# Transformer block with forgetting and differential attention, gated merge and normalized output

A Trainium2 kernel in raw Bass, and a series of changes to it. Each change is traced through the code, then its result is given.

The kernel streams the weights tile by tile through a four-slot ring, `w_raw`, `w_hi` and `w_lo`: the sync engine loads a slot, the scalar engine (for tile 0 the vector engine) writes the high part and the vector engine subtracts to get the low part. The tensor engine multiplies the scaled input, split in the same way into `hT_hi` and `hT_lo`, by these tiles and accumulates in the PSUM banks `Z`, while the work of the attention heads is interleaved between the weight tiles. The scalar and vector engines move finished banks to SBUF, the merged heads go back through transposes, and the last loops add the residual and normalize the output. All order between engines comes from counting semaphores: `raw_loaded`, `hi_ready`, `lo_ready` and `w_used` for the ring, `evac` for the banks, and one semaphore per stage for the heads. Tile 0 is loaded in two halves, with `first_half` counting the first DMA and a copy, so that the first matmuls can start early.

## The inputs

The reference program's inputs, by name, type and shape:

~~~text
x: float32 [1, 256, 2048]
g_norm: float32 [1, 2048]
w_in: float32 [1, 2048, 12296]
lambda_q1: float32 [1, 64]
lambda_k1: float32 [1, 64]
lambda_q2: float32 [1, 64]
lambda_k2: float32 [1, 64]
g_subln: float32 [1, 128]
b_forget: float32 [1, 8]
w_proj_a: float32 [1, 1024, 2048]
w_proj_b: float32 [1, 1024, 2048]
w_out: float32 [1, 2048, 2048]
g_final: float32 [2048]
~~~

## The kernel

This version passes the check below. Parts that the changes do not touch are left out, as marked.

~~~python
import math
import numpy as np
import concourse.bass as bass
from concourse import mybir
from contextlib import ExitStack
P = 128
D_MODEL = 2048
SEQ = 256
M_TILES = SEQ // P
KT = D_MODEL // P
HEADS = 8
HD = 128
QK = 64
WIDTH = 1024
ROPE_HALF = 8
EPS = 1e-6
NEG = -3.0e38
LAM_INIT = 0.8 - 0.6 * math.exp(-0.3 * 0)
CHUNK = 512
RING = 4
TILES = 8
Z_SLOTS = 3
FL_COLS = 2 * HD + HEADS
SLOT = 4 * FL_COLS
FL_COL = 8 * WIDTH
MERGE_COL = FL_COL + HEADS
N_HEADS = 2 * HEADS
MERGE, PROJ, OUT = N_HEADS, N_HEADS + 8, N_HEADS + 12
C_ZERO, C_MASK, C_TRI, C_IDENT, C_ONE = 0, P, 2 * P, 3 * P, 4 * P
C_COS, C_SIN, C_BF, C_GS, C_LAM = 5 * P, 5 * P + 16, 5 * P + 32, 5 * P + 40, 5 * P + 41
C_ALL = C_LAM + 4 * QK
def fill_of(c):
    return c if c < 2 else c + 1
def build(nc, x, xT, g_cols, consts_in, w_main, w_fl, g_final, out):
    fp32 = mybir.dt.float32
    fp32r = mybir.dt.float32r
    ALU = mybir.AluOpType
    ACT = mybir.ActivationFunctionType
    AX = mybir.AxisListType
    x_v = x[0].rearrange("(m p) n -> p m n", p=P)
    out_v = out[0].rearrange("(m p) n -> p m n", p=P)
    c_rows_dram = nc.dram_tensor("c_rows_dram", [HEADS, SEQ], fp32, kind="Internal").ap()
    ctx = ExitStack()
    with ctx:
        def sb(name, shape, dt=fp32):
            return ctx.enter_context(nc.sbuf_tensor(name, shape, dt))
        def bank(name):
            return ctx.enter_context(nc.psum_tensor(name, [P, 512], fp32))
        def sem(name):
            return ctx.enter_context(nc.semaphore(name))
        w_raw = sb("w_raw", [P, RING, SLOT])
        w_hi = sb("w_hi", [P, RING, SLOT], fp32r)
        w_lo = sb("w_lo", [P, RING, SLOT], fp32r)
        hT_hi = sb("hT_hi", [P, KT, SEQ], fp32r)
        hT_lo = sb("hT_lo", [P, KT, SEQ], fp32r)
        oT_hi = sb("oT_hi", [P, N_HEADS, SEQ], fp32r)
        oT_lo = sb("oT_lo", [P, N_HEADS, SEQ], fp32r)
        x_sb = sb("x_sb", [P, M_TILES * D_MODEL])
        gates = sb("gates", [P, M_TILES, 2 * D_MODEL])
        z_sb = sb("z_sb", [P, Z_SLOTS, M_TILES, CHUNK])
        rows = sb("rows", [P, HEADS * SEQ])
        consts = sb("consts", [P, C_ALL])
        g_col = sb("g_col", [P, KT])
        o_scale = sb("o_scale", [P, 2])
        lam_tmp = sb("lam_tmp", [P, 2, QK])
        lam_dot = sb("lam_dot", [P, 2])
        lam_exp = sb("lam_exp", [P, 2])
        neg_half = sb("neg_half", [P, M_TILES])
        neg_lam = sb("neg_lam", [P, 1])
        x_ssq = sb("x_ssq", [P, SEQ])
        ms = sb("ms", [P, M_TILES])
        rstd = sb("rstd", [P, M_TILES])
        half_rstd = sb("half_rstd", [P, M_TILES])
        fl = sb("fl", [P, M_TILES, HEADS])
        fl_abs = sb("fl_abs", [P, M_TILES, HEADS])
        log_f = sb("log_f", [P, M_TILES, HEADS])
        c_nat = sb("c_nat", [P, M_TILES, HEADS])
        c_neg = sb("c_neg", [HEADS, SEQ])
        qkT_hi = sb("qkT_hi", [P, 4 * P], fp32r)
        qkT_lo = sb("qkT_lo", [P, 4 * P], fp32r)
        bias = sb("bias", [P, 3 * P])
        rope_t = sb("rope_t", [P, 4, M_TILES, 4, ROPE_HALF])
        probs = sb("probs", [P, 2, 3 * P])
        table_probe = sb("table_probe", [P, 1])
        warm = sb("warm", [P, 3 * P])
        row_max = sb("row_max", [P, 4])
        neg_max = sb("neg_max", [P, 4])
        sums = sb("sums", [P, 4])
        inv = sb("inv", [P, 4])
        pT = sb("pT", [P, 3 * P])
        gate_tanh = sb("gate_tanh", [P, M_TILES, HD])
        gate = sb("gate", [P, M_TILES, HD])
        o_square = sb("o_square", [P, M_TILES, HD])
        og = sb("og", [P, M_TILES, HD])
        o_ssq = sb("o_ssq", [P, M_TILES])
        o_ms = sb("o_ms", [P, M_TILES])
        o_rstd = sb("o_rstd", [P, M_TILES])
        y_ssq = sb("y_ssq", [P, M_TILES, 5])
        y_part = sb("y_part", [P, M_TILES])
        zero_mask = consts[:, C_ZERO:C_ZERO + 2 * P]
        mask = consts[:, C_MASK:C_MASK + P]
        tri = consts[:, C_TRI:C_TRI + P]
        ident = consts[:, C_IDENT:C_IDENT + P]
        ones = consts[:, C_ONE:C_ONE + P]
        cos = consts[:, C_COS:C_COS + 16].rearrange("p (m c) -> p m c", m=M_TILES)
        sin = consts[:, C_SIN:C_SIN + 16].rearrange("p (m c) -> p m c", m=M_TILES)
        b_row = consts[:, C_BF:C_BF + HEADS]
        g_sub = consts[:, C_GS:C_GS + 1]
        lam_in = consts[:, C_LAM:C_LAM + 4 * QK].rearrange("p (i d) -> p i d", i=4)
        xT_sb = x_sb[:].rearrange("p (k n) -> p k n", k=KT)
        x_res = x_sb[:].rearrange("p (m n) -> p m n", m=M_TILES)
        x_sq = gates[:, 0, :].rearrange("p (k n) -> p k n", k=KT)
        m_a = z_sb[:, 0]
        m_b = z_sb[:, 1]
# ... lines 115 to 119 left out
        Z = [bank(f"Z{i}") for i in range(4)]
        A, B, C, Dk = bank("A"), bank("B"), bank("C"), bank("Dk")
        LAST = ((0, slice(3 * CHUNK, 4 * CHUNK), Z[0]),
                (1, slice(3 * CHUNK, 7 * CHUNK // 2), Z[1]), (1, slice(7 * CHUNK // 2, 4 * CHUNK), A))
        ACT_OUT, DVE_OUT, LAST_OUT = slice(0, 3 * CHUNK // 2), slice(3 * CHUNK // 2, 3 * CHUNK), slice(3 * CHUNK, 4 * CHUNK)
        raw_loaded = [sem(f"raw_loaded{i}") for i in range(RING)]
        first_half = sem("first_half")
        hi_ready, lo_ready, w_used = sem("hi_ready"), sem("lo_ready"), sem("w_used")
        evac = [sem("evac0"), sem("evac1")]
        x_loaded = [sem(f"x_loaded{i}") for i in range(TILES)]
        g_loaded, consts_loaded = sem("g_loaded"), sem("consts_loaded")
        warm_ready = sem("warm_ready")
        xh_ready, xl_ready, x_squared, x_summed = sem("xh_ready"), sem("xl_ready"), sem("x_squared"), sem("x_summed")
        ms_done, ms_ready, rstd_ready = sem("ms_done"), sem("ms_ready"), sem("rstd_ready")
        half_ready, pool_const = sem("half_ready"), sem("pool_const")
# ... lines 135 to 152 left out
        def width(t):
            return SLOT if 8 <= t < 12 else 2 * CHUNK
        def raw_count(t):
            return 16 * (t // RING + 1)
        def k_view(buf, t, k, n):
            return buf[:, t % RING, 0:k * n].rearrange("p (k n) -> p k n", k=k)
        block = ctx.enter_context(nc.Block())
        @block.sync
        def _(sp):
            def load(t):
                if t >= RING:
                    sp.wait_ge(lo_ready, t - RING + 1)
                src = w_fl[t - 8] if 8 <= t < 12 else w_main[t if t < 8 else t - 4]
                sp.dma_start(w_raw[:, t % RING, 0:width(t)], src).then_inc(raw_loaded[t % RING], 16)
            for t in range(TILES):
                sp.dma_start(xT_sb[:, 2 * t:2 * t + 2, :], xT[:, 2 * t:2 * t + 2, :]).then_inc(x_loaded[t], 16)
                if t == 0:
                    sp.dma_start(w_raw[:, 0, 0:CHUNK], w_main[0][:, 0:CHUNK]).then_inc(first_half, 16)
                    sp.dma_start(w_raw[:, 0, CHUNK:2 * CHUNK], w_main[0][:, CHUNK:2 * CHUNK]).then_inc(raw_loaded[0], 16)
                else:
                    load(t)
# ... lines 174 to 186 left out
        def _(pe):
            def split_product(acc, a_hi, a_lo, b_hi, b_lo, first, last):
                pe.matmul(acc, a_hi, b_hi, start=first, stop=False)
                pe.matmul(acc, a_hi, b_lo, start=False, stop=False)
                return pe.matmul(acc, a_lo, b_hi, start=False, stop=last)
            def tile(t, pair, stat_hi, stat_lo, k0, ks, n, first, last):
                pe.wait_ge(hi_ready, t + 1)
                pe.wait_ge(lo_ready, t + 1)
                hi, lo = k_view(w_hi, t, ks, n), k_view(w_lo, t, ks, n)
                for kk in range(ks):
                    for m in range(M_TILES):
                        tok = slice(m * P, (m + 1) * P)
                        mm = split_product(Z[2 * pair + m][:, 0:n], stat_hi[:, k0 + kk, tok], stat_lo[:, k0 + kk, tok],
                                           hi[:, kk], lo[:, kk], first and kk == 0, last and kk == ks - 1)
                mm.then_inc(w_used, 1)
            def banks_free(fill):
                pe.wait_ge(evac[0], fill - 1)
                pe.wait_ge(evac[1], fill - 1)
            def z_tile(c, j):
                tile(8 * c + j, fill_of(c) % 2, hT_hi, hT_lo, 2 * j, 2, CHUNK, j == 0, j == TILES - 1)
# ... lines 207 to 219 left out
            def scores(h):
# ... lines 221 to 224 left out
                for i in range(maps):
                    part = slice(0, P) if maps == 1 else slice(i * QK, (i + 1) * QK)
                    S = (B, C)[i]
                    split_product(S[:, 0:P], qkT_hi[part, 0:P], qkT_lo[part, 0:P],
# ... lines 229 to 232 left out
            def prob_transposes(h):
                if h < HEADS:
                    pe.wait_ge(exp_done, h + 1)
                else:
                    pe.wait_ge(probs_ready, h - HEADS + 1)
                for b in range(3):
                    mm = pe.transpose(Dk[:, b * P:(b + 1) * P], probs[:, 0, b * P:(b + 1) * P], ident)
                mm.then_inc(pT_done, 1)
            def values(h):
                pe.wait_ge(pT_ready, h + 1)
                if h + 1 < N_HEADS:
                    pe.wait_ge(qkT_ready, h + 2)
                for b, (q, k) in enumerate(((0, 0), (1, 0), (1, 1))):
                    mm = pe.matmul(A[:, q * P:(q + 1) * P], pT[:, b * P:(b + 1) * P],
                                   z_sb[:, h % Z_SLOTS, k, 2 * HD:3 * HD], start=b < 2, stop=b != 1)
                mm.then_inc(o_done, 1)
            def gated_transposes(h):
                pe.wait_ge(og_ready, h + 1)
                if h + 1 < N_HEADS:
                    pe.wait_ge(max_ready, h + 2)
                for m in range(M_TILES):
                    mm = pe.transpose(C[:, m * P:(m + 1) * P], og[:, m, :], ident)
                mm.then_inc(oT_done, 1)
            def merged_transposes(n):
                pe.wait_ge(m_ready, n + 1)
                for i in range(4):
                    for m in range(M_TILES):
                        mm = pe.transpose((A, B)[i // 2][:, (2 * (i % 2) + m) * P:(2 * (i % 2) + m + 1) * P],
                                          m_a[:, m, i * P:(i + 1) * P], ident)
                mm.then_inc(mT_done, 1)
            def attention(c, j):
                if j == 1:
                    if 0 <= c - 4 < N_HEADS:
                        gated_transposes(c - 4)
                    if 0 <= c - 3 < N_HEADS:
                        prob_transposes(c - 3)
                    if 0 <= c - 2 < N_HEADS:
                        head_transposes(c - 2)
                if j == 5:
                    if 0 <= c - 3 < N_HEADS:
                        values(c - 3)
                    if 0 <= c - 2 < N_HEADS:
                        scores(c - 2)
            pe.wait_ge(warm_ready, 1)
            for _ in range(3):
                pe.matmul(Dk[:, 0:3 * P], warm[:, 0:P], warm[:], start=True, stop=True)
            for j in range(TILES):
                hi, lo = k_view(w_hi, j, 2, CHUNK), k_view(w_lo, j, 2, CHUNK)
                for part, (x_part, w_part) in enumerate(((hT_hi, hi), (hT_lo, hi), (hT_hi, lo))):
                    for kk in range(2):
                        if part == 0:
                            pe.wait_ge(xh_ready, 2 * j + kk + 1)
                            if j == 0 and kk == 0:
                                pe.wait_ge(first_half, 17)
                            else:
                                pe.wait_ge(hi_ready, j + 1)
                        if part == 1:
                            pe.wait_ge(xl_ready, 2 * j + kk + 1)
                        if part == 2 and kk == 0:
                            pe.wait_ge(lo_ready, j + 1)
                        for m in range(M_TILES):
                            mm = pe.matmul(Z[m][:], x_part[:, 2 * j + kk, m * P:(m + 1) * P], w_part[:, kk],
                                           start=(j == 0 and part == 0 and kk == 0),
                                           stop=(j == TILES - 1 and part == 2 and kk == 1))
                mm.then_inc(w_used, 1)
            for j in range(4):
                tile(8 + j, 1, hT_hi, hT_lo, 4 * j, 4, FL_COLS, j == 0, j == 3)
                if j == 0:
                    pe.wait_ge(x_summed, 1)
                    pe.wait_ge(consts_loaded, 16)
                    for m in range(M_TILES):
                        mm = pe.matmul(A[:, m:m + 1], x_ssq[:, m * P:(m + 1) * P], ones[:, 0:1], start=True, stop=True)
                    mm.then_inc(ms_done, 1)
            banks_free(2)
            for j in range(4):
                tile(12 + j, 0, hT_hi, hT_lo, 4 * j, 4, 2 * HD, j == 0, j == 3)
            for c in range(2, PROJ):
                banks_free(fill_of(c))
                for j in range(TILES):
                    z_tile(c, j)
                    if c == 2 and j == 0:
                        pe.wait_ge(log_f_ready, 1)
                        pe.matmul(B[:, 0:HEADS], tri, log_f[:, 0, :], start=True, stop=True)
                        pe.matmul(B[:, HEADS:2 * HEADS], ones, log_f[:, 0, :], start=True, stop=False)
                        pe.matmul(B[:, HEADS:2 * HEADS], tri, log_f[:, 1, :], start=False, stop=True).then_inc(c_done, 1)
                    if c == 2 and j == 1:
                        pe.wait_ge(c_nat_ready, 1)
                        for m in range(M_TILES):
                            mm = pe.matmul(C[0:HEADS, m * P:(m + 1) * P], c_nat[:, m, :], ident, start=True, stop=True)
                        mm.then_inc(cT_done, 1)
                    if c == 2 and j == 5:
                        pe.wait_ge(c_neg_ready, 1)
                    attention(c, j)
            for n in range(4):
                for j in range(TILES):
                    branch = j // 4
                    if j % 4 == 0:
                        banks_free(25 + 2 * n + branch)
                    if n == 0 and j < 4:
                        pe.wait_ge(oT_lo_ready, HEADS + 2 * j + 2)
                    tile(8 * (PROJ + n) + j, 1 - branch, oT_hi, oT_lo, (HEADS if j < 4 else 0) + 2 * (j % 4), 2, CHUNK,
                         j % 4 == 0, j % 4 == 3)
                    if j == 1 and n > 0:
                        merged_transposes(n - 1)
            for n in range(3):
                banks_free(33 + n)
                for j in range(TILES):
                    if n == 0:
                        pe.wait_ge(mT_lo_ready, j + 1)
                    tile(8 * (OUT + n) + j, (33 + n) % 2, hT_hi, hT_lo, 2 * j, 2, CHUNK, j == 0, j == TILES - 1)
                    if n == 0 and j == 1:
                        merged_transposes(3)
            banks_free(36)
            for part, (m, y_cols, acc) in enumerate(LAST):
                tok = slice(m * P, (m + 1) * P)
                n = y_cols.stop - y_cols.start
                cols = slice(y_cols.start - 3 * CHUNK, y_cols.stop - 3 * CHUNK)
                for j in range(TILES):
                    t = 8 * (OUT + 3) + j
                    if part == 0:
                        pe.wait_ge(hi_ready, t + 1)
                        pe.wait_ge(lo_ready, t + 1)
                    hi, lo = (last_hi[:, j], last_lo[:, j]) if j < 4 else (k_view(w_hi, t, 2, CHUNK), k_view(w_lo, t, 2, CHUNK))
                    for kk in range(2):
                        k = 2 * j + kk
                        mm = split_product(acc[:, 0:n], hT_hi[:, k, tok], hT_lo[:, k, tok], hi[:, kk, cols],
                                           lo[:, kk, cols], k == 0, k == KT - 1)
                mm.then_inc(w_used, 1)
        @block.scalar
        def _(act):
            def split(t):
                if t >= RING:
                    act.wait_ge(w_used, t - RING + 1)
                act.wait_ge(raw_loaded[t % RING], raw_count(t))
                n = width(t)
                act.activation(w_hi[:, t % RING, 0:n], w_raw[:, t % RING, 0:n], ACT.Copy).then_inc(hi_ready, 1)
            def evacuate(c):
                act.wait_ge(w_used, 8 * c + 8)
                act.activation(z_sb[:, c % Z_SLOTS, 0], Z[2 * (fill_of(c) % 2)][:], ACT.Copy,
                               scale=rstd[:, 0:1]).then_inc(evac[0], 1)
            def x_part(j):
                act.wait_ge(x_loaded[j], 16)
                for kk in range(2):
                    k = 2 * j + kk
                    act.activation(hT_hi[:, k, :], xT_sb[:, k, :], ACT.Copy, scale=g_col[:, k:k + 1]).then_inc(xh_ready, 1)
            act.dma_start(g_col[:], g_cols).then_inc(g_loaded, 16)
            act.wait_ge(warm_ready, 1)
            act.activation(table_probe[:], warm[:, 0:1], ACT.Copy)
            act.wait_ge(g_loaded, 16)
            x_part(0)
            act.wait_ge(hi_ready, 1)
            for j in range(1, TILES):
                x_part(j)
                split(j)
            for j in range(TILES):
                act.activation(x_sq[:, 2 * j:2 * j + 2, :], xT_sb[:, 2 * j:2 * j + 2, :], ACT.Square,
                               scale=D_MODEL ** -0.5).then_inc(x_squared, 1)
                if j < 4:
                    split(8 + j)
            act.wait_ge(rstd_ready, 1)
            evacuate(0)
            split(12)
            act.wait_ge(w_used, 12)
            act.wait_ge(fl_ready, 1)
            act.activation(z_sb[:, 1, 0, 0:2 * HD], Z[2][:, 0:2 * HD], ACT.Copy, scale=rstd[:, 0:1]).then_inc(evac[0], 1)
            split(13)
            act.activation(fl_abs[:], fl[:], ACT.Abs).then_inc(act_step, 1)
            act.wait_ge(act_step, 1)
            act.activation(fl_abs[:], fl_abs[:], ACT.Exp, scale=-1.0).then_inc(act_step, 1)
            act.wait_ge(act_step, 2)
            act.activation(fl_abs[:], fl_abs[:], ACT.Ln, bias=1.0).then_inc(softplus_ready, 1)
            split(14)
            act.wait_ge(lam_dots, 2)
            act.activation(lam_exp[:], lam_dot[:], ACT.Exp).then_inc(lam_exps, 1)
            split(15)
            for t in range(16, 20):
                split(t)
            act.wait_ge(w_used, 16)
            act.activation(z_sb[:, 1, 0, 2 * HD:4 * HD], Z[0][:, 0:2 * HD], ACT.Copy, scale=rstd[:, 0:1]).then_inc(evac[0], 1)
            def head_qkT(h):
                act.wait_ge(qkT_done, h + 1)
                act.activation(qkT_hi[:], A[:], ACT.Copy).then_inc(qkT_hi_ready, 1)
            def head_pT(h):
                act.wait_ge(pT_done, h + 1)
                act.activation(pT[:], Dk[:, 0:3 * P], ACT.Copy).then_inc(pT_ready, 1)
            def tanh(h):
                act.wait_ge(evac[1], fill_of(h) + 1)
                act.wait_ge(evac[0], fill_of(h) + 1)
                act.activation(gate_tanh[:], z_sb[:, h % Z_SLOTS, :, 3 * HD:4 * HD], ACT.Tanh, scale=0.5).then_inc(tanh_ready, 1)
            def exps(h):
                act.wait_ge(max_ready, h + 1)
                maps, scale = (1, HD ** -0.5) if h < HEADS else (2, QK ** -0.5)
                for i in range(maps):
                    act.activation(probs[:, i, 0:P], probs[:, i, 0:P], ACT.Exp, bias=neg_max[:, 2 * i:2 * i + 1],
                                   scale=scale, accum_out=sums[:, 2 * i:2 * i + 1])
                    ins = act.activation(probs[:, i, P:3 * P], probs[:, i, P:3 * P], ACT.Exp,
                                         bias=neg_max[:, 2 * i + 1:2 * i + 2], scale=scale,
                                         accum_out=sums[:, 2 * i + 1:2 * i + 2])
                ins.then_inc(exp_done, 1)
            def out_square(h):
                act.wait_ge(o_done, h + 1)
                for m in range(M_TILES):
                    ins = act.activation(o_square[:, m, :], A[:, m * P:(m + 1) * P], ACT.Square,
                                         accum_out=o_ssq[:, m:m + 1])
                ins.then_inc(o_squared, 1)
            def gated_hi(h):
                branch = h // HEADS
                act.wait_ge(oT_done, h + 1)
                act.wait_ge(scale_ready, 1)
                act.activation(oT_hi[:, h, :], C[:, 0:SEQ], ACT.Copy, scale=o_scale[:, branch:branch + 1]).then_inc(oT_hi_ready, 1)
            def merge_tanh(c):
                act.wait_ge(w_used, 8 * c + 8)
                cols = slice((c - MERGE) * CHUNK, (c - MERGE + 1) * CHUNK)
                for m in range(M_TILES):
                    act.activation(gates[:, m, cols], Z[2 * (fill_of(c) % 2) + m][:], ACT.Tanh,
                                   scale=half_rstd[:, m:m + 1]).then_inc(evac[m], 1)
# ... lines 449 to 471 left out
            def merged_hi(n):
                act.wait_ge(mT_done, n + 1)
                for b in range(2):
                    act.activation(hT_hi[:, 4 * n + 2 * b:4 * n + 2 * b + 2, :], (A, B)[b][:].rearrange("p (a n) -> p a n", a=2),
                                   ACT.Copy, scale=0.5).then_inc(mT_hi_ready, 1)
            def square(m, piece, cols, residuals):
                act.wait_ge(evac[m], residuals)
                act.activation(square_out[:, m, 0:cols.stop - cols.start], y_sb[:, m, cols], ACT.Square, scale=D_MODEL ** -0.5,
                               accum_out=y_ssq[:, m, piece:piece + 1]).then_inc(y_squared, 1)
            for n in range(4):
                for j in range(TILES):
                    if j == 2 and n > 0:
                        merged_hi(n - 1)
                    split(8 * (PROJ + n) + j + RING)
            for n in range(3):
                for j in range(TILES):
                    if n == 0 and j == 2:
                        merged_hi(3)
                    t = 8 * (OUT + n) + j + RING
                    if n == 2 and j >= 4:
                        act.wait_ge(raw_loaded[t % RING], raw_count(t))
                        act.activation(last_hi[:, j - 4], k_view(w_raw, t, 2, CHUNK), ACT.Copy).then_inc(hi_ready, 1)
                    else:
                        split(t)
                for m in range(M_TILES):
                    square(m, n, slice(n * CHUNK, (n + 1) * CHUNK), 34 + n)
            for j in range(4, TILES):
                t = 8 * (OUT + 3) + j
                act.wait_ge(w_used, t - TILES + 1)
                act.wait_ge(raw_loaded[t % RING], raw_count(t))
                act.activation(k_view(w_hi, t, 2, CHUNK), k_view(w_raw, t, 2, CHUNK), ACT.Copy).then_inc(hi_ready, 1)
            for part, (m, cols, _) in enumerate(LAST):
                piece = 4 if part == 2 else 3
                square(m, piece, cols, 34 + piece)
                if part == 1:
                    continue
                act.wait_ge(yg_ready, 6)
                act.wait_ge(y_rstd_ready, m + 1)
                act.activation(yg[:, m, ACT_OUT], yg[:, m, ACT_OUT], ACT.Copy, scale=rstd[:, m:m + 1]).then_inc(out_ready[0], 1)
                act.wait_ge(out_ready[0], m + 1)
                act.dma_start(out_v[:, m, ACT_OUT], yg[:, m, ACT_OUT]).then_inc(out_stored, 16)
        @block.vector
        def _(dve):
            step = [0]
            def chained(ins):
                step[0] += 1
                ins.then_inc(dve_step, 1)
                dve.wait_ge(dve_step, step[0])
            def counted(ins):
                step[0] += 1
                ins.then_inc(dve_step, 1)
                return step[0]
            def split(t):
                dve.wait_ge(hi_ready, t + 1)
                n = width(t)
                dve.tensor_tensor(w_lo[:, t % RING, 0:n], w_raw[:, t % RING, 0:n], w_hi[:, t % RING, 0:n].bitcast(fp32),
                                  ALU.subtract).then_inc(lo_ready, 1)
            def evacuate(c):
                dve.wait_ge(w_used, 8 * c + 8)
                dve.tensor_scalar(z_sb[:, c % Z_SLOTS, 1], Z[2 * (fill_of(c) % 2) + 1][:], rstd[:, 1:2], None,
                                  ALU.mult).then_inc(evac[1], 1)
            def x_part(j):
                for kk in range(2):
                    k = 2 * j + kk
                    dve.wait_ge(xh_ready, k + 1)
                    dve.scalar_tensor_tensor(hT_lo[:, k, :], xT_sb[:, k, :], g_col[:, k:k + 1], hT_hi[:, k, :].bitcast(fp32),
                                             ALU.mult, ALU.subtract).then_inc(xl_ready, 1)
            dve.memset(warm[:], 0.0).then_inc(warm_ready, 1)
            dve.memset(o_scale[:, 0:1], 0.5)
            dve.wait_ge(g_loaded, 16)
            for j in range(TILES):
                if j == 0:
                    dve.wait_ge(first_half, 16)
                    dve.tensor_copy(w_hi[:, 0, 0:CHUNK], w_raw[:, 0, 0:CHUNK]).then_inc(first_half, 1)
                    dve.wait_ge(raw_loaded[0], 16)
                    dve.tensor_copy(w_hi[:, 0, CHUNK:2 * CHUNK], w_raw[:, 0, CHUNK:2 * CHUNK]).then_inc(hi_ready, 1)
                x_part(j)
                split(j)
            for j in range(3):
                split(8 + j)
            dve.wait_ge(x_squared, 8)
            dve.tensor_reduce(x_ssq[:], x_sq.rearrange("p k n -> p n k"), AX.X, ALU.add).then_inc(x_summed, 1)
            split(11)
            dve.wait_ge(ms_done, 1)
            dve.tensor_scalar(ms[:], A[:, 0:M_TILES], EPS, None, ALU.add).then_inc(ms_ready, 1)
            dve.wait_ge(rstd_ready, 1)
            dve.tensor_scalar(half_rstd[:], rstd[:], 0.5, None, ALU.mult).then_inc(half_ready, 1)
            evacuate(0)
            split(12)
            dve.wait_ge(w_used, 12)
            for m in range(M_TILES):
                ins = dve.scalar_tensor_tensor(fl[:, m, :], Z[2 + m][:, 2 * HD:FL_COLS], rstd[:, m:m + 1], b_row,
                                               ALU.mult, ALU.add)
            ins.then_inc(fl_ready, 1)
            dve.tensor_scalar(z_sb[:, 1, 1, 0:2 * HD], Z[3][:, 0:2 * HD], rstd[:, 1:2], None, ALU.mult).then_inc(evac[1], 1)
            split(13)
            for i in range(2):
                dve.tensor_tensor_reduce(lam_tmp[:, i], lam_in[:, 2 * i, :], lam_in[:, 2 * i + 1, :], 1.0, 0.0,
                                         ALU.mult, ALU.add, lam_dot[:, i:i + 1]).then_inc(lam_dots, 1)
            split(14)
            dve.wait_ge(softplus_ready, 1)
            dve.scalar_tensor_tensor(log_f[:], fl[:], 0.0, fl_abs[:], ALU.min, ALU.subtract).then_inc(log_f_ready, 1)
            split(15)
            dve.wait_ge(lam_exps, 1)
            chained(dve.tensor_tensor(neg_lam[:], lam_exp[:, 1:2], lam_exp[:, 0:1], ALU.subtract))
            dve.tensor_scalar(neg_lam[:], neg_lam[:], -LAM_INIT, None, ALU.add)
            dve.tensor_scalar(o_scale[:, 1:2], g_sub, 0.5 * (1.0 - LAM_INIT), None, ALU.mult).then_inc(scale_ready, 1)
            for t in range(16, 20):
# ... lines 580 to 582 left out
            def masked_max(h):
# ... lines 584 to 586 left out
                for i in range(1 if h < HEADS else 2):
                    add0, add1 = (bias[:, 0:P], bias[:, P:3 * P]) if h < HEADS else (mask, zero_mask)
                    S = (B, C)[i]
                    counted(dve.tensor_tensor_reduce(probs[:, i, 0:P], S[:, 0:P], add0, 1.0, NEG, ALU.add, ALU.max,
                                                     row_max[:, 2 * i:2 * i + 1]))
                    n = counted(dve.tensor_tensor_reduce(probs[:, i, P:3 * P], S[:, P:3 * P], add1, 1.0, NEG, ALU.add, ALU.max,
                                                         row_max[:, 2 * i + 1:2 * i + 2]))
                dve.wait_ge(dve_step, n)
                if h < HEADS:
                    ins = dve.tensor_scalar(neg_max[:, 0:2], row_max[:, 0:2], -(HD ** -0.5), None, ALU.mult)
                else:
                    ins = dve.tensor_scalar(neg_max[:], row_max[:], -(QK ** -0.5), None, ALU.mult)
                ins.then_inc(max_ready, 1)
            def head_qkT_lo(h):
                dve.wait_ge(qkT_hi_ready, h + 1)
                dve.tensor_tensor(qkT_lo[:], A[:], qkT_hi[:].bitcast(fp32), ALU.subtract).then_inc(qkT_ready, 1)
            def gate_product(h):
                dve.wait_ge(tanh_ready, h + 1)
                return counted(dve.scalar_tensor_tensor(gate[:], gate_tanh[:], 1.0, z_sb[:, h % Z_SLOTS, :, 3 * HD:4 * HD],
                                                        ALU.add, ALU.mult))
            def normalizers(h):
                dve.wait_ge(exp_done, h + 1)
                if h < HEADS:
                    counted(dve.reciprocal(inv[:, 0:2], sums[:, 0:2]))
                else:
                    chained(dve.reciprocal(inv[:], sums[:]))
                    chained(dve.tensor_scalar(inv[:, 2:4], inv[:, 2:4], neg_lam[:, 0:1], None, ALU.mult))
            def combine_maps(h):
                for m, sl in enumerate((slice(0, P), slice(P, 3 * P))):
                    n = counted(dve.tensor_scalar(probs[:, 1, sl], probs[:, 1, sl], inv[:, 2 + m:3 + m], None, ALU.mult))
                dve.wait_ge(dve_step, n)
                for m, sl in enumerate((slice(0, P), slice(P, 3 * P))):
                    ins = dve.scalar_tensor_tensor(probs[:, 0, sl], probs[:, 0, sl], inv[:, m:m + 1],
                                                   probs[:, 1, sl], ALU.mult, ALU.add)
                ins.then_inc(probs_ready, 1)
            def gated(h, gate_step):
                if h < HEADS:
                    dve.wait_ge(o_done, h + 1)
                    factor = inv
                else:
                    dve.wait_ge(o_rstd_ready, h - HEADS + 1)
                    factor = o_rstd
                dve.wait_ge(dve_step, gate_step)
                for m in range(M_TILES):
                    ins = dve.scalar_tensor_tensor(og[:, m, :], A[:, m * P:(m + 1) * P], factor[:, m:m + 1],
                                                   gate[:, m, :], ALU.mult, ALU.mult)
                ins.then_inc(og_ready, 1)
            def gated_lo(h):
                branch = h // HEADS
                dve.wait_ge(oT_hi_ready, h + 1)
                dve.scalar_tensor_tensor(oT_lo[:, h, :], C[:, 0:SEQ], o_scale[:, branch:branch + 1],
                                         oT_hi[:, h, :].bitcast(fp32), ALU.mult, ALU.subtract).then_inc(oT_lo_ready, 1)
            for c in range(2, PROJ):
                for j in range(TILES):
# ... lines 641 to 655 left out
                    if j == 5:
# ... lines 657 to 660 left out
                        if HEADS <= c - 3 < N_HEADS:
                            dve.wait_ge(o_squared, c - 3 - HEADS + 1)
                            dve.tensor_scalar(o_ms[:], o_ssq[:], 1.0 / HD, EPS, ALU.mult, ALU.add).then_inc(o_ms_ready, 1)
                    if j == 6:
                        if HEADS <= c - 3 < N_HEADS:
# ... lines 666 to 672 left out
            def merged_lo(n):
                for b in range(2):
                    dve.wait_ge(mT_hi_ready, 2 * n + (b + 1))
                    dve.scalar_tensor_tensor(hT_lo[:, 4 * n + 2 * b:4 * n + 2 * b + 2, :],
                                             (A, B)[b][:].rearrange("p (a n) -> p a n", a=2),
                                             0.5, hT_hi[:, 4 * n + 2 * b:4 * n + 2 * b + 2, :].bitcast(fp32),
                                             ALU.mult, ALU.subtract).then_inc(mT_lo_ready, 1)
            def gate_branch(n, branch, dst):
                dve.wait_ge(w_used, 8 * (PROJ + n) + 4 + 4 * branch)
                cols = slice(n * CHUNK + branch * D_MODEL, (n + 1) * CHUNK + branch * D_MODEL)
                for m in range(M_TILES):
                    dve.scalar_tensor_tensor(dst[:, m, :], gates[:, m, cols], 1.0, Z[2 * (1 - branch) + m][:],
                                             ALU.add, ALU.mult).then_inc(evac[m], 1)
            dve.wait_ge(evac[0], 25)
            dve.wait_ge(evac[1], 25)
            for n in range(4):
# ... lines 689 to 695 left out
                dve.wait_ge(evac[1], 2 * n + 27)
                dve.tensor_tensor(m_a, m_a, m_b, ALU.add).then_inc(m_ready, 1)
            dve.wait_ge(xres_loaded, 16)
            def residual(m, n):
                sl = slice(n * CHUNK, (n + 1) * CHUNK)
                dve.tensor_tensor(y_sb[:, m, sl], Z[2 * ((33 + n) % 2) + m][:], x_res[:, m, sl], ALU.add).then_inc(evac[m], 1)
            for n in range(3):
                for j in range(TILES):
# ... lines 704 to 706 left out
                    if n == 2 and j >= 4:
                        dve.wait_ge(hi_ready, t + 1)
                        dve.tensor_tensor(last_lo[:, j - 4], k_view(w_raw, t, 2, CHUNK), last_hi[:, j - 4].bitcast(fp32),
                                          ALU.subtract).then_inc(lo_ready, 1)
# ... lines 711 to 718 left out
            dve.wait_ge(y_squared, 6)
            dve.tensor_reduce(ms[:], y_ssq[:, :, 0:3], AX.X, ALU.add).then_inc(y_ms_ready, 1)
            dve.wait_ge(y_ms_ready, 1)
            dve.tensor_scalar(y_part[:], ms[:], EPS, None, ALU.add).then_inc(y_ms_ready, 1)
            for part, (m, cols, acc) in enumerate(LAST):
                dve.wait_ge(w_used, 8 * (OUT + 3) + part + 1)
                dve.tensor_tensor(y_sb[:, m, cols], acc[:, 0:cols.stop - cols.start], x_res[:, m, cols],
                                  ALU.add).then_inc(evac[m], 1)
                dve.wait_ge(y_squared, 7 + part)
                dve.wait_ge(y_ms_ready, 2 + part)
                if part == 1:
                    dve.tensor_tensor(y_part[:, 1:2], y_ssq[:, 1, 3:4], y_part[:, 1:2], ALU.add).then_inc(y_ms_ready, 1)
                    continue
                dve.tensor_tensor(ms[:, m:m + 1], y_ssq[:, m, 3 + m:4 + m], y_part[:, m:m + 1], ALU.add).then_inc(y_ms_ready, 1)
                dve.wait_ge(y_rstd_ready, m + 1)
                dve.wait_ge(yg_ready, 6)
# ... lines 735 to 739 left out
        def _(pool):
            step = [0]
            def chained(ins):
                step[0] += 1
                ins.then_inc(pool_step, 1)
                pool.wait_ge(pool_step, step[0])
            pool.memset(neg_half[:], -0.5).then_inc(pool_const, 1)
            pool.wait_ge(hi_ready, 5)
            pool.dma_start(consts[:], consts_in).then_inc(consts_loaded, 16)
            pool.wait_ge(pool_const, 1)
# ... lines 750 to 756 left out
            def head_bias(h):
                if h > 0:
                    pool.wait_ge(max_ready, h)
                for m, sl in enumerate((slice(0, P), slice(P, 3 * P))):
                    n = (m + 1) * P
                    step[0] += 1
                    pool.tensor_tensor(bias[:, sl].unsqueeze(1), rows[:].rearrange("p (h n) -> p h n", h=HEADS)[:, h:h + 1, 0:n],
                                       c_nat[:, m, h:h + 1].unsqueeze(2).to_broadcast([P, 1, n]),
                                       ALU.add).then_inc(pool_step, 1)
                pool.wait_ge(pool_step, step[0])
                for sl in (slice(0, P), slice(2 * P, 3 * P)):
                    pool.tensor_tensor(bias[:, sl], bias[:, sl], mask, ALU.add).then_inc(bias_ready, 1)
            def rope(h):
                pool.wait_ge(evac[0], fill_of(h) + 1)
# ... lines 771 to 804 left out
def laid_out(w, width, ks):
    k, n = w.shape[0] // P, w.shape[1]
    v = w.reshape(k // ks, ks, P, n // width, width)
    return v.transpose(3, 0, 2, 1, 4).reshape(-1, P, ks * width)
def kernel(x, g_norm, w_in, lambda_q1, lambda_k1, lambda_q2, lambda_k2, g_subln, b_forget,
# ... lines 810 to 844 left out
    for name, value in named.items():
        a = np.ascontiguousarray(value, dtype=np.float32)
        arrays[f"in_{name}"] = a
        args.append(nc.dram_tensor(f"in_{name}", a.shape, mybir.dt.from_np(a.dtype), kind="ExternalInput").ap())
    args.append(nc.dram_tensor("out_y", (1, SEQ, D_MODEL), mybir.dt.float32, kind="ExternalOutput").ap())
# ... lines 850 to 853 left out
~~~

## The check

Each version is built for the chip and then run in the instruction-level simulator with its race detector on. The run must end, and the outputs must be finite and agree with the reference within bounds. A version can fail by a data race (a PSUM bank conflict among them), a semaphore race, a deadlock, NaN or inf, wrong values, a read of memory that it has not written, or a refusal by the build. The simulator fills memory that was never written with NaN and refuses most reads of bytes that still belong to an earlier tile.

## Change 1, to the kernel above

~~~diff
--- before.py
+++ after.py
@@ -81,7 +81,6 @@
         bias = sb("bias", [P, 3 * P])
         rope_t = sb("rope_t", [P, 4, M_TILES, 4, ROPE_HALF])
         probs = sb("probs", [P, 2, 3 * P])
-        table_probe = sb("table_probe", [P, 1])
         warm = sb("warm", [P, 3 * P])
         row_max = sb("row_max", [P, 4])
         neg_max = sb("neg_max", [P, 4])
@@ -376,11 +375,14 @@
                     k = 2 * j + kk
                     act.activation(hT_hi[:, k, :], xT_sb[:, k, :], ACT.Copy, scale=g_col[:, k:k + 1]).then_inc(xh_ready, 1)
             act.dma_start(g_col[:], g_cols).then_inc(g_loaded, 16)
-            act.wait_ge(warm_ready, 1)
-            act.activation(table_probe[:], warm[:, 0:1], ACT.Copy)
             act.wait_ge(g_loaded, 16)
             x_part(0)
-            act.wait_ge(hi_ready, 1)
+            act.wait_ge(first_half, 16)
+            act.activation(w_hi[:, 0, 0:CHUNK], w_raw[:, 0, 0:CHUNK], ACT.Copy).then_inc(first_half, 1)
+            act.wait_ge(raw_loaded[0], 16)
+            act.activation(w_hi[:, 0, CHUNK:2 * CHUNK], w_raw[:, 0, CHUNK:2 * CHUNK], ACT.Copy).then_inc(first_half, 1)
+            act.wait_ge(first_half, 18)
+            act.sem_inc(hi_ready, 1)
             for j in range(1, TILES):
                 x_part(j)
                 split(j)
@@ -540,11 +542,6 @@
             dve.memset(o_scale[:, 0:1], 0.5)
             dve.wait_ge(g_loaded, 16)
             for j in range(TILES):
-                if j == 0:
-                    dve.wait_ge(first_half, 16)
-                    dve.tensor_copy(w_hi[:, 0, 0:CHUNK], w_raw[:, 0, 0:CHUNK]).then_inc(first_half, 1)
-                    dve.wait_ge(raw_loaded[0], 16)
-                    dve.tensor_copy(w_hi[:, 0, CHUNK:2 * CHUNK], w_raw[:, 0, CHUNK:2 * CHUNK]).then_inc(hi_ready, 1)
                 x_part(j)
                 split(j)
             for j in range(3):
~~~

The change drops `table_probe` and its activation, moves both copies into `w_hi[:, 0]` from the vector to the scalar engine, and raises `hi_ready` with `sem_inc` after a wait on `first_half`. Two things are to be checked: whether `first_half` at 17 and at 18 implies that the first and both `w_hi` halves are written, and whether `hi_ready` at 1 orders both copies before `split(0)` on the vector engine.

`first_half` gets 16 from the DMA of `w_main[0][:, 0:CHUNK]` and 1 from each of the two scalar-engine copies into `w_hi[:, 0]`, 18 in all. The first copy stands behind `act.wait_ge(first_half, 16)`, so no copy mixes with a partial DMA count. The Trainium skill's PSUM page states that the ScalarE queue is strict FIFO, and the copy of columns 0 to 511 is ahead. Hence 17 covers the half that the tensor engine reads at `kk == 0`, and 18 covers both.

`act.sem_inc(hi_ready, 1)` is not attached to a copy, and the same page warns that a sequencer increment can fire while engine work is in flight. Here `act.wait_ge(first_half, 18)` precedes it, and the two copies' increments fire on completion. The vector engine's own increment of `hi_ready` is deleted, and `split(1)` comes later in the scalar stream. So 1 means all 1024 columns are written; `split(0)` waits for `hi_ready` at 1 and reads them afterwards. The deleted `table_probe` had no printed reader.

Verdict: it passes the check.

Result: the version passed the check.

## Change 2, on top of change 1

~~~diff
--- before.py
+++ after.py
@@ -281,10 +281,7 @@
                     for kk in range(2):
                         if part == 0:
                             pe.wait_ge(xh_ready, 2 * j + kk + 1)
-                            if j == 0 and kk == 0:
-                                pe.wait_ge(first_half, 17)
-                            else:
-                                pe.wait_ge(hi_ready, j + 1)
+                            pe.wait_ge(hi_ready, j + 1) if j > 0 else pe.wait_ge(first_half, 16 + 1 + kk)
                         if part == 1:
                             pe.wait_ge(xl_ready, 2 * j + kk + 1)
                         if part == 2 and kk == 0:
~~~

The change makes the tensor engine's hi-by-hi matmuls of weight tile 0 wait on `first_half` at 17 and 18, where the second wait was on `hi_ready`. Two things are to be checked: whether `first_half` at 18 implies that `w_hi[:, 0, CHUNK:2 * CHUNK]` is written, and whether tiles with `j > 0` still wait for `hi_ready` at `j + 1` before reading `w_hi`.

`hi[:, 1]` of `k_view(w_hi, j, 2, CHUNK)` at `j` 0 is columns 512 to 1023 of slot 0. The new wait for it is `first_half` at `16 + 1 + 1`, which is 18. The DMA of the first half gives 16, and the scalar engine's two copies into `w_hi[:, 0]` give 1 each on completion. The sum is exactly 18, so 18 is out of reach until both copies are done. Part 1 reads the same `hi` later in the tensor engine's stream. Part 2 reads `lo` behind `pe.wait_ge(lo_ready, j + 1)`, which `split(0)` on the vector engine raises after its own wait on `hi_ready`.

For `j > 0` the conditional is decided at build time and emits `pe.wait_ge(hi_ready, j + 1)` at both values of `kk`. The scalar engine raises `hi_ready` to 1 with `sem_inc`, then once per `split(j)`, in a queue that the Trainium skill's PSUM page calls strict FIFO. Values 2 to 8 therefore stand for tiles 1 to 7 written, and each read of `w_hi` follows its split.

Verdict: it passes the check.

Result: the version passed the check.

## Change 3, on top of change 1

~~~diff
--- before.py
+++ after.py
@@ -81,6 +81,7 @@
         bias = sb("bias", [P, 3 * P])
         rope_t = sb("rope_t", [P, 4, M_TILES, 4, ROPE_HALF])
         probs = sb("probs", [P, 2, 3 * P])
+        table_probe = sb("table_probe", [P, 1])
         warm = sb("warm", [P, 3 * P])
         row_max = sb("row_max", [P, 4])
         neg_max = sb("neg_max", [P, 4])
@@ -542,6 +543,11 @@
             dve.memset(o_scale[:, 0:1], 0.5)
             dve.wait_ge(g_loaded, 16)
             for j in range(TILES):
+                if j == 0:
+                    dve.wait_ge(first_half, 16)
+                    dve.tensor_copy(w_hi[:, 0, 0:CHUNK], w_raw[:, 0, 0:CHUNK]).then_inc(first_half, 1)
+                    dve.wait_ge(raw_loaded[0], 16)
+                    dve.tensor_copy(w_hi[:, 0, CHUNK:2 * CHUNK], w_raw[:, 0, CHUNK:2 * CHUNK]).then_inc(hi_ready, 1)
                 x_part(j)
                 split(j)
             for j in range(3):
~~~

The change allocates `table_probe` again and puts the two copies into `w_hi[:, 0]` back on the vector engine, beside those on the scalar engine. Two things are to be checked: whether all writes to `w_hi[:, 0]` are ordered against one another and against its readers, and whether each value of `first_half` and `hi_ready` still implies the copies that its waiters rely on.

The scalar engine writes `w_hi[:, 0, 0:CHUNK]` behind `act.wait_ge(first_half, 16)`, and the vector engine now writes the same 512 columns behind `dve.wait_ge(first_half, 16)`. The 16 comes from one DMA, so one event releases both. The scalar engine's earlier waits are `g_loaded` and `x_loaded[0]`, and the vector engine's is `g_loaded`: all are raised by DMAs. Neither engine has waited for the other, so the two writes are unordered and race. The columns from `CHUNK` on are written twice behind `raw_loaded[0]` in the same way. `table_probe` is only allocated.

`first_half` can now reach 19, so 18 can be the vector copy plus the scalar engine's first copy. `hi_ready` gets 1 from `act.sem_inc(hi_ready, 1)` and 1 from the vector engine's second copy, 2 for tile 0 alone. The vector engine's `split(1)`, waiting for 2, can then read `w_hi[:, 1]` unwritten, which harms a chip too. That fault needs finished copies; the unordered first writes are met before it.

Verdict: it fails with a data race.

Result: the version failed with a data race.

~~~text
RaceCondition: Single-core race (core 0)
WRITE(w_hi) without proper synchronization with prior op WRITE(w_hi) which is DVE instruction #3, but this WRITE is only synchronized with DVE instructions through #0.
Prior Instruction I-6130 : DVE TensorCopy wait:S[first_half]>=16 out=[dt.float32r@w_hi_set:[[4224, 128], [1, 512]]] in=[dt.float32@w_raw_set:[[4224, 128], [1, 512]]]  update:S[first_half]++1
Current Instruction I-4975 : ACT Activation wait:S[first_half]>=16 out=[dt.float32r@w_hi_set:[[4224, 128], [1, 512]]] in=[dt.float32@w_raw_set:[[4224, 128], [1, 512]], 0, 1, 0] func=ActivationFunctionType.Copy  update:S[first_half]++1
~~~
